# A change to a kernel

A Trainium2 kernel in Tile for eight cores. Each change is traced through the code before it is run; then its result is given, and at the end why.

## The inputs

From the reference program:

~~~python
D_MODEL = 1024
BATCH = 1
SEQ = 512
DEPTH = 2
N_A_LAYERS = DEPTH // 2
N_B_LAYERS = DEPTH - N_A_LAYERS
GDN_HEADS = 8
GDN_DK = 128
GDN_DV = 128
GDN_QK_WIDTH = GDN_HEADS * GDN_DK
GDN_V_WIDTH = GDN_HEADS * GDN_DV
GDN_CONV = 4
GDN_CHUNK = 64
GDN_IN_WIDTH = 2 * GDN_QK_WIDTH + 2 * GDN_V_WIDTH + 2 * GDN_HEADS
FOX_HEADS = 16
FOX_HD = 64
FOX_WIDTH = FOX_HEADS * FOX_HD
FOX_QBLOCK = 128
KV_WIDTH = 2 * FOX_WIDTH + FOX_HEADS
D_FF = int(math.ceil(8 * D_MODEL / 3 / 256) * 256)
RMS_EPS = 1e-6
kernel_name = "yoco_gdn_fox_hybrid"
_drawn_inputs = setup_float32
def setup_float32(seed: int = 0) -> dict:
    key = jax.random.key(0)
    ks = jax.random.split(key, 20)
    f32 = jnp.float32
    def w(k, shape, fan_in):
        return jax.random.normal(k, shape, f32) * (fan_in ** -0.5)
    def gain(k, shape):
        return 1.0 + 0.1 * jax.random.normal(k, shape, f32)
    x = jax.random.normal(ks[0], (BATCH, SEQ, D_MODEL), f32)
    a_init = jax.random.uniform(ks[9], (N_A_LAYERS, GDN_HEADS), f32, 1.0, 16.0)
    dt = jnp.exp(jax.random.uniform(ks[10], (N_A_LAYERS, GDN_HEADS), f32, math.log(1e-3), math.log(0.1)))
    return {
        "x": x,
        "pre_mix_norm": gain(ks[1], (DEPTH, D_MODEL)),
        "post_mix_norm": gain(ks[2], (DEPTH, D_MODEL)),
        "pre_ffn_norm": gain(ks[3], (DEPTH, D_MODEL)),
        "post_ffn_norm": gain(ks[4], (DEPTH, D_MODEL)),
        "w_ffn_in": w(ks[5], (DEPTH, D_MODEL, 2 * D_FF), D_MODEL),
        "w_ffn_out": w(ks[6], (DEPTH, D_FF, D_MODEL), D_FF),
        "gdn_w_in": w(ks[7], (N_A_LAYERS, D_MODEL, GDN_IN_WIDTH), D_MODEL),
        "gdn_conv": w(ks[8], (N_A_LAYERS, GDN_CONV, 2 * GDN_QK_WIDTH + GDN_V_WIDTH), GDN_CONV),
        "gdn_a_log": jnp.log(a_init),
        "gdn_dt_bias": dt + jnp.log(-jnp.expm1(-dt)),
        "gdn_out_norm": gain(ks[11], (N_A_LAYERS, GDN_DV)),
        "gdn_w_out": w(ks[12], (N_A_LAYERS, GDN_V_WIDTH, D_MODEL), GDN_V_WIDTH),
        "kv_norm": gain(ks[13], (D_MODEL,)),
        "w_kv": w(ks[14], (D_MODEL, KV_WIDTH), D_MODEL),
        "b_forget": 2.0 + 0.5 * jax.random.normal(ks[15], (FOX_HEADS,), f32),
        "fox_w_q": w(ks[16], (N_B_LAYERS, D_MODEL, FOX_WIDTH), D_MODEL),
        "fox_w_o": w(ks[17], (N_B_LAYERS, FOX_WIDTH, D_MODEL), FOX_WIDTH),
    }
def setup_float32(seed=0):
    import zlib
    import numpy as np
    out = dict(_drawn_inputs(seed))
    spreads = {}
    factors = {}
    for name, (base, spread) in spreads.items():
        noise = np.random.default_rng([zlib.crc32(name.encode()), seed]).standard_normal(out[name].shape)
        drawn = base * np.exp(spread * noise) if base else spread * noise
        out[name] = __import__('jax').numpy.asarray(drawn.astype(out[name].dtype))
    for name, factor in factors.items():
        out[name] = (out[name] * factor).astype(out[name].dtype)
    return out
def setup_inputs():
    return {k: jnp.asarray(v).astype(jnp.bfloat16) for k, v in setup_float32(0).items()}
~~~

## The kernel

This version passes the check below. Parts that the changes do not touch are left out, as marked.

~~~python
import math
import ml_dtypes
import numpy as np
import concourse.bass as bass
from concourse import mybir
CORES = [list(range(8))]
ALU = mybir.AluOpType
DepClass = mybir.DependencyClass
ACTF = mybir.ActivationFunctionType
AX = mybir.AxisListType.X
BF = mybir.dt.bfloat16
F32 = mybir.dt.float32
EPS = 1e-6
NEG = -1e30
LEVELS = [1, 2, 4, 8, 16, 32, 64]
# ... lines 16 to 24 left out
def _constants():
# ... lines 26 to 28 left out
    for s in LEVELS:
# ... lines 30 to 34 left out
def kernel(tc, ins, outs):
    nc = tc.nc
    out = outs[0]
    PE, V, S, G, Q = nc.tensor, nc.vector, nc.scalar, nc.gpsimd, nc.sync
# ... lines 39 to 42 left out
    with tc.sbuf_pool(name="sb", bufs=1) as pool, tc.sbuf_pool(name="wk", bufs=2) as work, tc.sbuf_pool(name="one", bufs=1) as one, tc.psum_pool(name="pa", bufs=4) as pa, tc.psum_pool(name="pb", bufs=4) as pb:
        def sb(name, shape, dt=BF):
            return pool.tile(shape, dt, name=name)
        def wk(tag, shape, dt=BF):
            return work.tile(shape, dt, name=tag, tag=tag)
        turn = [0]
        def bank(which=None, bf=False):
            if which is None:
                which = turn[0]
                turn[0] ^= 1
            shape, dt = ([128, 1024], BF) if bf else ([128, 512], F32)
            return (pb.tile(shape, dt, name="psb", tag="psb") if which else pa.tile(shape, dt, name="psa", tag="psa"))
        def bankb(which=None):
            return bank(which, True)
        xs = wk("hg", [128, 4, 1024])
        for b in range(4):
            Q.dma_start(out=xs[:, b, :], in_=ins["x"][0][b * 128:(b + 1) * 128])
        identt = sb("identt", [128, 128])
        S.dma_start(out=identt[:], in_=id_d[:, :])
        ident = identt[:]
        rows = sb("rows", [128, 128])
        S.dma_start(out=rows[0:16], in_=ins["pre_mix_norm"][:, :].rearrange("l (k p) -> (l k) p", p=128))
        pid = Q.partition_id()
        win = ins["gdn_w_in"][0].rearrange("(k p) c -> p k c", p=128)
        wqkvz = sb("wqkvz", [128, 8, 512])
        def load_w(j):
            Q.dma_start(out=wqkvz[:, :, j * 128:(j + 1) * 128], in_=win[:, :, bass.ds(pid * 128 + j * 1024, 128)])
# ... lines 70 to 73 left out
        gsc = sb("gsc", [128, 2])
        Q.dma_start(out=gsc[:, 0:1], in_=ins["gdn_a_log"][:, :].partition_broadcast(128).rearrange("q a b -> q (a b)"))
        Q.dma_start(out=gsc[:, 1:2], in_=ins["gdn_dt_bias"][:, :].partition_broadcast(128).rearrange("q a b -> q (a b)"))
# ... lines 77 to 83 left out
        maskB = cb[:, 128:256]
        lmask = [cb[:, 256 + 64 * i:320 + 64 * i] for i in range(7)]
        o1 = 256 + 64 * 7
        m1t = cb[:, o1:o1 + 64]
        trib = cb[:, o1 + 64:o1 + 192]
        for j in (0, 2, 3):
            load_w(j)
        for i, nm in enumerate(["post_mix_norm", "pre_ffn_norm", "post_ffn_norm"]):
            Q.dma_start(out=rows[16 * i + 16:16 * i + 32], in_=ins[nm][:, :].rearrange("l (k p) -> (l k) p", p=128))
        Q.dma_start(out=rows[64:72], in_=ins["kv_norm"][:].rearrange("(k p) -> k p", p=128))
# ... lines 94 to 120 left out
        wo = one.tile([128, 8, 1024], BF, name="wo", tag="wo")
        Q.dma_start(out=wo[:], in_=ins["fox_w_o"][0].rearrange("(k p) c -> p k c", p=128))
        def order(after, before, cls=DepClass.NoSync):
            tc.add_manual_dep(after.ins, before.ins.name, mybir.DependencyInfo(cls, mybir.DependencyReason.DATA), reason="order")
        acts, tables = [], []
        def act(*a, **kw):
            i = S.activation(*a, **kw)
            if tables:
                order(i, tables[-1])
            acts.append(i)
            return i
        def table(name):
            t = S.preload_act_table_set(name)
            for i in acts:
                order(t, i)
            if tables:
                order(t, tables[-1])
            acts.clear()
            tables.append(t)
        LNEXP, SILU = "natural_log_exp_and_others", "silu_and_others"
        table(LNEXP)
        epst = sb("epst", [128, 2], F32)
        V.memset(epst[:, 0:1], EPS)
        V.memset(epst[:, 1:2], math.log(128.0 ** -0.5))
        eps = epst[:, 0:1]
        onesb_t = sb("onesb", [128, 128])
        V.memset(onesb_t[:], 1.0)
        onesb = onesb_t[:]
        onesf_t = sb("onesf", [128, 128], F32)
        V.memset(onesf_t[:], 1.0)
        onesf = onesf_t[:]
        cpad = sb("cpad", [128, 3, 515])
        V.memset(cpad[:, :, 0:3], 0.0)
        normf = sb("normf", [128, 72], F32)
        def nbc(i):
            return normf[:, i * 8:i * 8 + 8].unsqueeze(2).to_broadcast([128, 8, 64])
        PRE_MIX, POST_MIX, PRE_FFN, POST_FFN, KVN = 0, 2, 4, 6, 8
        def v3(t):
            return t[:].rearrange("p (k t) -> p k t", k=8)
        def ch(i):
            return slice(i * 128, (i + 1) * 128)
        def all_gather(dst, src, pattern="R p k t -> S p k (R t)"):
            with tc.collective(replica_groups=CORES, shared_outs=[dst], sems=1) as cc:
                (s,) = cc.sems
                inc = cc.remote_dma_broadcast_einops(dst, src, remote_sem=s, repeat=pattern)
                cc.wait_inc(s, inc, acquire=[dst])
        def all_to_all(dst, src):
            with tc.collective(replica_groups=CORES, shared_outs=[dst], sems=1) as cc:
                (s,) = cc.sems
                inc = cc.remote_dma_broadcast_einops(dst, src, remote_sem=s, rearrange="R p S f -> S p R f")
                cc.wait_inc(s, inc, acquire=[dst])
        def rstd_of(src, tag):
            sq = wk("sq", [128, 512])
            act(sq[:], src, ACTF.Square)
            ss = bank()
            for k in range(8):
                PE.matmul(ss[:, 0:64], onesb, sq[:, k * 64:(k + 1) * 64], start=(k == 0), stop=(k == 7))
            rs = wk("rs", [128, 64], F32)
            act(rs[:], ss[:, 0:64], ACTF.Ln, bias=eps, scale=1.0 / 1024)
            act(rs[:], rs[:], ACTF.Exp, scale=-0.5)
            return rs
        def residual(xin, fps, wi, name):
            fw = wk("fw", [128, 512], F32)
            V.tensor_tensor(v3(fw), v3(fps), nbc(wi), ALU.mult)
            rs = rstd_of(fps[:], name)
            V.tensor_tensor(v3(fw), v3(fw), rs[:].unsqueeze(1).to_broadcast([128, 8, 64]), ALU.mult)
            xo = sb(name, [128, 512], F32)
            V.tensor_tensor(xo[:], fw[:], xin[:], ALU.add)
            return xo
        def normed(xin, wi, name):
            h = sb(name, [128, 512])
            rs = rstd_of(xin[:], name)
            if wi is None:
                V.tensor_tensor(v3(h), v3(xin), rs[:].unsqueeze(1).to_broadcast([128, 8, 64]), ALU.mult)
            else:
                xw = wk("xw", [128, 512], F32)
                V.tensor_tensor(v3(xw), v3(xin), nbc(wi), ALU.mult)
                V.tensor_tensor(v3(h), v3(xw), rs[:].unsqueeze(1).to_broadcast([128, 8, 64]), ALU.mult)
            return h
        def gathered(h, name):
# ... lines 201 to 335 stand in the diff
        U = sb("U", [128, 512])
# ... lines 337 to 447 stand in the diff
                if i == 0:
# ... lines 449 to 483 stand in the diff
        bff = sb("bff", [128, 2], F32)
        V.tensor_copy(bff[:], bfg[:])
        xtp = bankb(1)
        for k in range(8):
            PE.transpose(xtp[:, k * 64:(k + 1) * 64], xq[:, ch(k)], ident[0:64, 0:64])
        x0 = sb("x0", [128, 512], F32)
        V.tensor_copy(x0[:], xtp[:, 0:512])
        def out_proj(o_, w_, name):
            oall = sb(name, [128, 8, 64])
            all_to_all(oall[:], v3(o_))
            p_ = bank()
            for c in range(8):
                for h in range(8):
                    PE.matmul(p_[:, c * 64:(c + 1) * 64], w_[:, h, c * 128:(c + 1) * 128], oall[:, h, :], start=(h == 0), stop=(h == 7))
            return p_
        def ffn(l, xin, wpre, wpost, name):
            h = normed(xin, wpre, "h" + name)
            hT = gathered(h, "hg" + name)
            ac = one.tile([128, 3, 512], BF, name="act", tag="act")
            table(SILU)
            for m, (f0, fn) in enumerate(FT):
                gp, up_ = bank(), bank()
                for p_, off in ((gp, 0), (up_, 352)):
                    for k in range(8):
                        PE.matmul(p_[0:fn, :], wgu[l][:, k, off + f0:off + f0 + fn], hT[:, k, :], start=(k == 0), stop=(k == 7))
                sg = wk("sg", [128, 512])
                act(sg[0:fn], gp[0:fn, :], ACTF.Silu)
                V.tensor_tensor(ac[0:fn, m, :], sg[0:fn], up_[0:fn, :], ALU.mult)
            table(LNEXP)
            fp = bank()
            for pc in range(4):
                fs = one.tile([128, 8, 128], BF, name="fs%d" % pc, tag="fs%d" % pc)
                fr = one.tile([128, 8, 128], BF, name="fr%d" % pc, tag="fr%d" % pc)
                for c2 in range(2):
                    c = pc * 2 + c2
                    p_ = bank()
                    for m, (f0, fn) in enumerate(FT):
                        PE.matmul(p_[:], w2[l][0:fn, m, c * 128:(c + 1) * 128], ac[0:fn, m, :], start=(m == 0), stop=(m == 2))
                    (V.tensor_copy if c2 == 0 else S.copy)(fs[:, :, c2 * 64:(c2 + 1) * 64], tok3(p_[:]))
                all_to_all(fr[:], fs[:])
                for r in range(8):
                    PE.matmul(fp[:, pc * 128:(pc + 1) * 128], ident, fr[:, r, :], start=(r == 0), stop=(r == 7))
            return residual(xin, fp, wpost, "x" + name)
        mixA = out_proj(og, wout, "oallA")
        x1 = residual(x0, mixA, POST_MIX, "x1")
        x2 = ffn(0, x1, PRE_FFN, POST_FFN, "A")
        for k in range(8):
            V.tensor_scalar(wk_[:, k, :], wk_[:, k, :], normf[:, 64 + k:65 + k], None, ALU.mult)
            V.tensor_scalar(wv_[:, k, :], wv_[:, k, :], normf[:, 64 + k:65 + k], None, ALU.mult)
            V.tensor_scalar(wf_[:, k, :], wf_[:, k, :], normf[:, 64 + k:65 + k], None, ALU.mult)
            V.tensor_scalar(wq_[:, k, :], wq_[:, k, :], normf[:, 8 + k:9 + k], None, ALU.mult)
        ka = [sb("ka%d" % h, [128, 512]) for h in range(2)]
        qa = [sb("qa%d" % h, [128, 512]) for h in range(2)]
        for h in range(2):
            G.memset(ka[h][:], 0.0)
            G.memset(qa[h][:], 1.0)
        xh = normed(x2, None, "xh")
        hB = gathered(xh, "hB")
        fps = bank()
        for j in range(4):
            for k in range(8):
                PE.matmul(fps[:, 2 * j:2 * j + 2], hB[:, k, j * 128:(j + 1) * 128], wf_[:, k, :], start=(k == 0), stop=(k == 7))
        fl = sb("fl", [128, 4, 8], F32)
        fv, fa, ff = [fl[:, i, :].rearrange("p (j h) -> p j h", h=2) for i in range(3)]
        V.tensor_tensor(fv, fps[:, 0:8].rearrange("p (j h) -> p j h", h=2), bff[:].unsqueeze(1).to_broadcast([128, 4, 2]), ALU.add)
        act(fl[:, 1, :], fl[:, 0, :], ACTF.Abs)
        act(fl[:, 1, :], fl[:, 1, :], ACTF.Exp, scale=-1.0)
        act(fl[:, 1, :], fl[:, 1, :], ACTF.Ln, bias=1.0)
        V.scalar_tensor_tensor(fl[:, 2, :], fl[:, 0, :], 0.0, fl[:, 1, :], ALU.min, ALU.subtract)
        cps = bank()
        for j in range(4):
            PE.matmul(cps[:, 2 * j:2 * j + 2], tri, ff[:, j, :], start=True, stop=(j == 0))
            for jj in range(j):
                PE.matmul(cps[:, 2 * j:2 * j + 2], onesf, ff[:, jj, :], start=False, stop=(jj == j - 1))
        nck = sb("nck", [128, 8], F32)
        V.tensor_scalar(nck[:], cps[:, 0:8], -1.0, None, ALU.mult)
        spl = sb("spl", [128, 8, 3])
        rem = sb("rem", [128, 8], F32)
        V.tensor_copy(spl[:, :, 0], nck[:])
        V.tensor_tensor(rem[:], nck[:], spl[:, :, 0], ALU.subtract)
        V.tensor_copy(spl[:, :, 1], rem[:])
        V.tensor_tensor(rem[:], rem[:], spl[:, :, 1], ALU.subtract)
        V.tensor_copy(spl[:, :, 2], rem[:])
        augp = bank()
        for h in range(2):
            a0 = 64 - 64 * h
            for j in range(4):
                PE.matmul(augp[a0:a0 + 3, ch(j)], spl[:, 2 * j + h, :], ident, start=True, stop=True)
            V.tensor_copy(ka[h][a0:a0 + 3, :], augp[a0:a0 + 3, :])
        kp, qp2 = bank(), bank()
# ... lines 574 to 577 left out
        for h in range(2):
            hs = slice(64 * h, 64 * h + 64)
            V.tensor_copy(ka[h][hs, :], kp[hs, :])
            act(qa[h][hs, :], qp2[hs, :], ACTF.Copy, scale=0.125)
        vp = bank()
        for j in range(4):
            for k in range(8):
                PE.matmul(vp[:, ch(j)], hB[:, k, j * 128:(j + 1) * 128], wv_[:, k, :], start=(k == 0), stop=(k == 7))
# ... lines 586 to 589 left out
        for i in range(4):
            for h in range(2):
                n = 128 * (i + 1)
                sp = bank()
                PE.matmul(sp[:, 0:n], qa[h][:, ch(i)], ka[h][:, 0:n], start=True, stop=False)
                PE.matmul(sp[:, ch(i)], ident, maskA, start=False, stop=True)
                V.tensor_reduce(mx[:, 2 * i + h:2 * i + h + 1], sp[:, 0:n], AX, ALU.max)
                V.tensor_scalar(Dm[:, h, ch(i)], ident, mx[:, 2 * i + h:2 * i + h + 1], -1.0, ALU.mult, ALU.mult)
        pT = [[sb("pT%d%d" % (h, j), [128, 512 - 128 * j]) for j in range(4)] for h in range(2)]
        for j in range(4):
            for h in range(2):
                n = 512 - 128 * j
                tp = bank()
                PE.matmul(tp[:, 0:n], ka[h][:, ch(j)], qa[h][:, 128 * j:512], start=True, stop=False)
                PE.matmul(tp[:, 0:n], onesb, Dm[:, h, 128 * j:512], start=False, stop=False)
                PE.matmul(tp[:, 0:128], ident, maskB, start=False, stop=True)
                act(pT[h][j][:], tp[:, 0:n], ACTF.Exp)
        po, psu = bank(), bank()
        for h in range(2):
            hs = slice(64 * h, 64 * h + 64)
            for j in range(4):
                PE.matmul(po[hs, 128 * j:512], va[:, j, hs], pT[h][j][:], start=(j == 0), stop=(j == 3))
            for j in range(4):
                PE.matmul(psu[hs, 128 * j:512], onesb[:, 0:64], pT[h][j][:], start=(j == 0), stop=(j == 3))
        lns = wk("lnr", [128, 512], F32)
        act(lns[:], psu[:], ACTF.Ln)
        rns = wk("lnr", [128, 512], F32)
        act(rns[:], lns[:], ACTF.Exp, scale=-1.0)
        of = sb("of", [128, 512])
        V.tensor_tensor(of[:], po[:], rns[:], ALU.mult)
# ... lines 620 to 624 left out
        xo = bankb()
        for k in range(8):
            a0 = 64 * (k // 4)
            PE.transpose(xo[a0:a0 + 64, (k % 4) * 128:(k % 4) * 128 + 128], xb[:, k * 64:(k + 1) * 64], ident)
        fo = sb("fo", [128, 512])
        V.tensor_copy(fo[:], xo[:, 0:512])
        fa_ = wk("hg", [128, 8, 512])
        all_gather(fa_[:], fo[:], "R p f -> S p R f")
        for hf in range(2):
            Q.dma_start(out=out[0].rearrange("(r t) d -> t r d", r=8)[:, :, hf * 512:(hf + 1) * 512], in_=fa_[64 * hf:64 * hf + 64, :, :])
~~~

## The check

Each version is built for the chip and then run in the instruction-level simulator with its race detector on. The run must end, and the outputs must be finite and agree with the reference within bounds. A version can fail by a data race, a semaphore race, a deadlock, NaN or inf, wrong values, a read of memory that it has not written, or a refusal by the build. The simulator fills memory that was never written with NaN and refuses most reads of bytes that still belong to an earlier tile. Tile gives a tile its slot at its first write; tiles of one tag take their slots in the order in which the code first writes them, while other ready work may be reordered; a deadlock over slots is found when the kernel is built.

## Change 1, to the kernel above

~~~diff
--- before.py
+++ after.py
@@ -201,135 +201,176 @@
             t = wk("hg", [128, 8, 512])
             all_gather(t[:], v3(h))
             return t
+        def tok3(ap):
+            return ap.rearrange("p (r t) -> p r t", r=8)
+        def half(t, s, which):
+            return t.rearrange("p (n two s) -> p n two s", two=2, s=s)[:, :, which, :]
+        def ns(ap, s):
+            return ap.rearrange("p (n s) -> p n s", s=s)
+        def bc128(c):
+            return c.to_broadcast([128, 128])
+        def colb(c):
+            return c.unsqueeze(2).to_broadcast([128, 4, 128])
         zz = sb("zz", [128, 512])
         V.memset(zz[:], 0.0)
+        Ws = [[sb("W%d_%d" % (i, j), [128, 256]) for i in range(1, 7)] for j in range(2)]
+        for i in range(6):
+            for j in range(2):
+                G.memset(Ws[j][i][:], 0.0)
         def warm(n):
             for _ in range(n):
                 w_ = bank(1)
                 PE.matmul(w_[:], zz[:, 0:128], zz[:], start=True, stop=True)
-        warm(12)
-        nps = bankb(1)
-        PE.transpose(nps[:, 0:16], rows[0:16, :], ident[0:16, 0:16])
-        V.tensor_copy(normf[:, 0:16], nps[:, 0:16])
-        ssx = sb("ssx", [128, 4, 4], F32)
+        manual = tc.manual_schedule(engines={mybir.EngineType.PE, mybir.EngineType.Activation, mybir.EngineType.DVE})
+        manual.__enter__()
         junk = [one.tile([128, 512], BF, name="junk%d" % i, tag="junk%d" % i) for i in range(2)]
         hA = wk("hg", [128, 8, 512])
-        for hf in range(2):
-            tps = [bankb(0) for _ in range(2)]
+        ssx = sb("ssx", [128, 4, 4], F32)
+        identft = sb("identf", [128, 128], F32)
+        identf = identft[:]
+        V.tensor_copy(identf, ident)
+        T = [sb("T%d" % i, [128, 256]) for i in range(2)]
+        X = [sb("X%d" % i, [128, 256]) for i in range(2)]
+        def stats(b):
+            act(junk[0][:], xs[:, b, 0:512], ACTF.Square, accum_out=ssx[:, 0, b:b + 1])
+            V.tensor_tensor_reduce(junk[1][:], xs[:, b, 512:1024], xs[:, b, 512:1024], 1.0, 0.0, ALU.mult, ALU.add, ssx[:, 1, b:b + 1])
+        def xpose(hf, tps):
             for b in (2 * hf, 2 * hf + 1):
-                sa, sv, rr = [ssx[:, i, b:b + 1] for i in range(3)]
-                act(junk[0][:], xs[:, b, 0:512], ACTF.Square, accum_out=sa)
-                V.tensor_tensor_reduce(junk[1][:], xs[:, b, 512:1024], xs[:, b, 512:1024], 1.0, 0.0, ALU.mult, ALU.add, sv)
-                V.tensor_scalar(sv, sv, 1.0 / 1024, EPS, ALU.mult, ALU.add)
-                act(rr, sa, ACTF.Ln, bias=sv, scale=1.0 / 1024)
-                act(rr, rr, ACTF.Exp, scale=-0.5)
-                V.tensor_scalar(xs[:, b, :], xs[:, b, :], rr, None, ALU.mult)
                 for k in range(8):
                     c0 = (k % 4) * 256 + (b % 2) * 128
                     PE.transpose(tps[k // 4][:, c0:c0 + 128], xs[:, b, ch(k)], ident)
-            for k in range(8):
+        def evac(hf, tps):
+            for k in (0, 4, 1, 5, 2, 6, 3, 7):
                 src = tps[k // 4][:, (k % 4) * 256:(k % 4) * 256 + 256]
                 dst = hA[:, k, hf * 256:hf * 256 + 256]
                 if k < 4:
                     V.tensor_scalar(dst, src, normf[:, k:k + 1], None, ALU.mult)
                 else:
                     act(dst, src, ACTF.Copy, scale=normf[:, k:k + 1])
-        def tok3(ap):
-            return ap.rearrange("p (r t) -> p r t", r=8)
+        warm(5)
+        nps = bankb(1)
+        PE.transpose(nps[:, 0:16], rows[0:16, :], ident[0:16, 0:16])
+        stats(0)
+        V.tensor_copy(normf[:, 0:16], nps[:, 0:16])
+        tps0 = [bankb(0) for _ in range(2)]
+        xpose(0, tps0)
+        evac(0, tps0)
+        tps1 = [bankb(0) for _ in range(2)]
+        xpose(1, tps1)
+        stats(1)
+        evac(1, tps1)
+        stats(2)
+        stats(3)
+        rr = ssx[:, 2, :]
+        V.tensor_tensor(rr, ssx[:, 0, :], ssx[:, 1, :], ALU.add)
+        act(rr, rr, ACTF.Ln, bias=eps, scale=1.0 / 1024)
+        act(rr, rr, ACTF.Exp, scale=-0.5)
+        def proj(j, which):
+            p_ = bank(which)
+            def mms(ks):
+                for k in ks:
+                    PE.matmul(p_[:], wqkvz[:, k, ch(j)], hA[:, k, :], start=(k == 0), stop=(k == 7))
+            return p_, mms
+        kproj, kmm = proj(1, 0)
+        kmm(range(8))
         cps_ = bankb(1)
         PE.transpose(cps_[:, 0:13], rowc[0:13, :], ident[0:13, 0:13])
         ctf = sb("ctf", [128, 13], F32)
         V.tensor_copy(ctf[:], cps_[:, 0:13])
         onf = ctf[:, 12:13]
+        cdiag = sb("cdiag", [128, 12, 128])
+        for j in (4, 5, 6, 7):
+            V.tensor_scalar(cdiag[:, j, :], ident, ctf[:, j:j + 1], None, ALU.mult)
+        for j in (0, 1, 2, 3, 8, 9, 10, 11):
+            G.tensor_scalar(cdiag[:, j, :], ident, ctf[:, j:j + 1], None, ALU.mult)
+        rsp = bank(0)
+        for i in range(4):
+            PE.matmul(rsp[:, ch(i)], bc128(rr[:, i:i + 1]), identf, start=True, stop=True)
+        rsb = sb("rsb", [128, 512], F32)
+        act(rsb[:], rsp[:], ACTF.Copy)
         ba = bank(1)
         for j in range(4):
             for k in range(8):
                 PE.matmul(ba[:, 2 * j:2 * j + 2], hA[:, k, ch(j)], wba[:, k, :], start=(k == 0), stop=(k == 7))
-        def proj(j):
-            p_ = bank(j != 1)
-            for k in range(8):
-                PE.matmul(p_[:], wqkvz[:, k, ch(j)], hA[:, k, :], start=(k == 0), stop=(k == 7))
-            return p_
-        kproj = proj(1)
-        cdiag = sb("cdiag", [128, 12, 128])
-        for j in (4, 5, 6, 7, 0, 1, 2, 3, 8, 9, 10, 11):
-            (V if j // 4 == 1 else G).tensor_scalar(cdiag[:, j, :], ident, ctf[:, j:j + 1], None, ALU.mult)
+        gsf = sb("gsf", [128, 4], F32)
+        V.tensor_copy(gsf[:, 0:2], gsc[:])
+        act(gsf[:, 2:3], gsf[:, 0:1], ACTF.Exp)
+        nega, dtb = gsf[:, 2:3], gsf[:, 1:2]
+        bav = ba[:, 0:8].rearrange("p (j c) -> p c j", c=2)
+        sm = sb("sm", [128, 18, 4], F32)
+        vv = sm[:, 0:2, :]
+        sp2 = sm[:, 2:4, :]
+        spb, spa = sm[:, 2, :], sm[:, 3, :]
+        g, lnb, beta, nG, eG, ekd, egl, be, Gc, Gb = [sm[:, i, :] for i in range(6, 16)]
+        V.tensor_tensor(vv, bav, rr.unsqueeze(1).to_broadcast([128, 2, 4]), ALU.mult)
+        V.tensor_scalar(vv[:, 0, :], vv[:, 0, :], -1.0, None, ALU.mult)
+        V.tensor_scalar(vv[:, 1, :], vv[:, 1, :], dtb, None, ALU.add)
+        act(sp2, vv, ACTF.Abs)
+        act(sp2, sp2, ACTF.Exp, scale=-1.0)
+        act(sp2, sp2, ACTF.Ln, bias=1.0)
+        V.tensor_tensor(cpad[:, 1, 3:515], kproj[:], rsb[:], ALU.mult)
         trif = sb("trif", [128, 128], F32)
-        G.tensor_copy(trif[:], trib)
+        V.tensor_copy(trif[:], trib)
         tri = trif[:]
-        identft = sb("identf", [128, 128], F32)
-        G.tensor_copy(identft[:], ident)
-        identf = identft[:]
+        V.scalar_tensor_tensor(sp2, vv, 0.0, sp2, ALU.max, ALU.add)
+        V.tensor_scalar(g, spa, nega, -1.0, ALU.mult, ALU.mult)
+        V.tensor_scalar(lnb, spb, -1.0, None, ALU.mult)
+        qproj, qmm = proj(0, 1)
+        qmm(range(3))
         def conv(j, which):
             p_ = bank(which)
             for i in range(4):
                 PE.matmul(p_[:], cdiag[:, 4 * j + i, :], cpad[:, j, i:i + 512], start=(i == 0), stop=(i == 3))
             return p_
-        def sigm(src, name):
-            e = wk("sg_e", [128, 512], F32)
-            act(e[:], src, ACTF.Exp, scale=-1.0)
-            act(e[:], e[:], ACTF.Ln, bias=1.0)
-            sg = wk("sg_s", [128, 512])
-            act(sg[:], e[:], ACTF.Exp, scale=-1.0)
-            return sg
-        def conv_silu(j, p_, which, halves=1):
-            V.tensor_copy(cpad[:, j, 3:515], p_[:])
-            c_ps = conv(j, which)
-            sg = sigm(c_ps[:], "sg%d" % j)
-            c_ = sb("cv%d" % j, [128, 512])
-            V.tensor_tensor(c_[:], c_ps[:], sg[:], ALU.mult)
-            return c_
-        def l2n(c_, j, which):
-            sq = wk("sq", [128, 512])
-            V.tensor_tensor(sq[:], c_[:], c_[:], ALU.mult)
-            p_ = bank(which)
-            PE.matmul(p_[:], onesb, sq[:], start=True, stop=True)
-            lnr = wk("lnr", [128, 512], F32)
-            act(lnr[:], p_[:], ACTF.Ln, bias=eps)
-            rn = wk("rn", [128, 512])
-            if j == 0:
-                act(rn[:], lnr[:], ACTF.Exp, scale=-0.5, bias=epst[:, 1:2])
-            else:
-                act(rn[:], lnr[:], ACTF.Exp, scale=-0.5)
-            t = sb("qk%d" % j, [128, 512])
-            V.tensor_tensor(t[:], c_[:], rn[:], ALU.mult)
-            return t
-        ck = conv_silu(1, kproj, 0)
-        gsf = sb("gsf", [128, 4], F32)
-        V.tensor_copy(gsf[:, 0:2], gsc[:])
-        act(gsf[:, 2:3], gsf[:, 0:1], ACTF.Exp)
-        V.tensor_scalar(gsf[:, 2:3], gsf[:, 2:3], -1.0, None, ALU.mult)
-        nega, dtb = gsf[:, 2:3], gsf[:, 1:2]
-        bav = ba[:, 0:8].rearrange("p (j c) -> p c j", c=2)
-        sm = sb("sm", [128, 16, 4], F32)
-        vv = sm[:, 0:2, :]
-        sp2 = sm[:, 2:4, :]
-        y2 = sm[:, 4:6, :]
-        spb, spa = sm[:, 2, :], sm[:, 3, :]
-        g, lnb, beta, nG, eG, ekd, egl, be = [sm[:, i, :] for i in range(6, 14)]
-        V.tensor_scalar(vv[:, 0, :], bav[:, 0, :], -1.0, None, ALU.mult)
-        V.tensor_scalar(vv[:, 1, :], bav[:, 1, :], dtb, None, ALU.add)
-        act(sp2, vv, ACTF.Abs)
-        act(sp2, sp2, ACTF.Exp, scale=-1.0)
-        act(sp2, sp2, ACTF.Ln, bias=1.0)
-        V.scalar_tensor_tensor(sp2, vv, 0.0, sp2, ALU.max, ALU.add)
-        V.tensor_scalar(g, spa, nega, None, ALU.mult)
-        V.tensor_scalar(lnb, spb, -1.0, None, ALU.mult)
+        sg_ = {}
+        def sig1(src, n):
+            sg_[n] = (wk("sg_e", [128, 512], F32), wk("sg_s", [128, 512]))
+            act(sg_[n][0][:], src, ACTF.Exp, scale=-1.0)
+        def sig2(n):
+            act(sg_[n][0][:], sg_[n][0][:], ACTF.Ln, bias=1.0)
+        def sig3(n):
+            act(sg_[n][1][:], sg_[n][0][:], ACTF.Exp, scale=-1.0)
+            return sg_[n][1]
+        convk = conv(1, 0)
         gps = bank(1)
         PE.matmul(gps[:, 0:4], tri, g, start=True, stop=True)
         PE.matmul(gps[:, 4:8], onesf, g, start=True, stop=True)
+        V.tensor_tensor(Gb, gps[:, 0:4], lnb, ALU.add)
         V.tensor_scalar(nG, gps[:, 0:4], -1.0, None, ALU.mult)
-        def bc128(c):
-            return c.to_broadcast([128, 128])
+        V.tensor_copy(Gc, gps[:, 0:4])
+        V.tensor_tensor(ekd, gps[:, 4:8], nG, ALU.add)
+        qmm(range(3, 5))
+        sig1(convk[:], "k")
+        sig2("k")
         growb = bank(0)
         for i in range(4):
-            PE.matmul(growb[:, ch(i)], bc128(g[:, i:i + 1]), tri, start=True, stop=False)
-            PE.matmul(growb[:, ch(i)], bc128(lnb[:, i:i + 1]), identf, start=False, stop=False)
+            PE.matmul(growb[:, ch(i)], bc128(Gb[:, i:i + 1]), identf, start=True, stop=False)
             PE.matmul(growb[:, ch(i)], ident, maskB, start=False, stop=True)
+        sgk = sig3("k")
+        ck = sb("cv1", [128, 512])
+        V.tensor_tensor(ck[:], convk[:], sgk[:], ALU.mult)
+        sqk = wk("sq", [128, 512])
+        V.tensor_tensor(sqk[:], ck[:], ck[:], ALU.mult)
+        qmm(range(5, 8))
         decTb = sb("decTb", [128, 512])
         for i in range(4):
             act(decTb[:, ch(i)], growb[:, ch(i)], ACTF.Exp, bias=nG[:, i:i + 1])
-        kT = l2n(ck, 1, 0)
+        vproj, vmm = proj(2, 1)
+        vmm(range(0, 4))
+        V.tensor_tensor(cpad[:, 0, 3:515], qproj[:], rsb[:], ALU.mult)
+        for i in range(2):
+            for t in (T, X):
+                V.tensor_copy(t[i][:].rearrange("p (i c) -> p i c", i=2), ident.unsqueeze(1).to_broadcast([128, 2, 128]))
+        kn = bank(0)
+        PE.matmul(kn[:], onesb, sqk[:], start=True, stop=True)
+        vmm(range(4, 8))
+        lnr = wk("lnr", [128, 512], F32)
+        act(lnr[:], kn[:], ACTF.Ln, bias=eps)
+        rnk = wk("rn", [128, 512])
+        act(rnk[:], lnr[:], ACTF.Exp, scale=-0.5)
+        kT = sb("kT", [128, 512])
+        V.tensor_tensor(kT[:], ck[:], rnk[:], ALU.mult)
+        convq = conv(0, 1)
         kkp = bank(0)
         for i in range(4):
             PE.matmul(kkp[:, ch(i)], kT[:, ch(i)], kT[:, ch(i)], start=True, stop=True)
@@ -337,111 +378,171 @@
         for g2 in range(2):
             gs = slice(256 * g2, 256 * g2 + 256)
             V.tensor_tensor(U[:, gs], kkp[:, gs], decTb[:, gs], ALU.mult)
-        T = [sb("T%d" % i, [128, 256]) for i in range(2)]
-        X = [sb("X%d" % i, [128, 256]) for i in range(2)]
-        Ws = [[sb("W%d_%d" % (i, j), [128, 256]) for i in range(1, 7)] for j in range(2)]
-        for i in range(2):
-            for t in (T, X):
-                V.tensor_copy(t[i][:].rearrange("p (i c) -> p i c", i=2), ident.unsqueeze(1).to_broadcast([128, 2, 128]))
-        for i in range(6):
-            for j in range(2):
-                G.memset(Ws[j][i][:], 0.0)
-        def half(t, s, which):
-            return t.rearrange("p (n two s) -> p n two s", two=2, s=s)[:, :, which, :]
-        def ns(ap, s):
-            return ap.rearrange("p (n s) -> p n s", s=s)
-        for li, s in enumerate(LEVELS):
-            for j in range(2):
-                Tj, Xj = T[j], X[j]
-                wp = bank(0)
+        V.tensor_tensor(cpad[:, 2, 3:515], vproj[:], rsb[:], ALU.mult)
+        wps = {}
+        def stepA_pe(li, j):
+            s = LEVELS[li]
+            wp = wps[j] = bank(0)
+            for i in range(2):
+                r_ = half(ident if s == 1 else T[j][:, ch(i)], s, 0)
+                PE.matmul(ns(wp[:, i * 64:(i + 1) * 64], s), U[:, ch(2 * j + i)], r_, start=True, stop=True)
+        def stepA_dve(li, j):
+            s = LEVELS[li]
+            wp = wps[j]
+            if s == 1:
+                w1 = wk("w1", [128, 128])
+                V.tensor_tensor(w1[:].rearrange("p (i c) -> p i c", i=2), wp[:, 0:128].rearrange("p (i c) -> p i c", i=2),
+                                lmask[0].unsqueeze(1).to_broadcast([128, 2, 64]), ALU.mult)
+                V.tensor_tensor(half(T[j][:], 1, 0), half(T[j][:], 1, 0), w1[:].unsqueeze(2), ALU.add)
+                return
+            V.tensor_tensor(half(Ws[j][li - 1][:], s, 0).rearrange("p (i n) s -> p i n s", i=2), wp[:, 0:128].rearrange("p (i n s) -> p i n s", i=2, s=s),
+                            ns(lmask[li], s).unsqueeze(1).to_broadcast([128, 2, 64 // s, s]), ALU.mult)
+        def stepX1(j):
+            x1 = wk("x1", [128, 128])
+            V.tensor_tensor(x1[:].rearrange("p (i c) -> p i c", i=2), half(U[:, 256 * j:256 * j + 256], 1, 1).rearrange("p (i n) o -> p i (n o)", i=2),
+                            m1t.unsqueeze(1).to_broadcast([128, 2, 64]), ALU.mult)
+            V.tensor_tensor(half(X[j][:], 1, 1), half(X[j][:], 1, 1), x1[:].unsqueeze(2), ALU.add)
+        def stepB(li, j):
+            s = LEVELS[li]
+            W, Xj = Ws[j][li - 1], X[j]
+            if s != 64:
+                ut = bank(0)
                 for i in range(2):
-                    r_ = half(ident if s == 1 else Tj[:, ch(i)], s, 0)
-                    PE.matmul(ns(wp[:, i * 64:(i + 1) * 64], s), U[:, ch(2 * j + i)], r_, start=True, stop=True)
-                if s == 1:
-                    w1 = wk("w1", [128, 128])
-                    V.tensor_tensor(w1[:].rearrange("p (i c) -> p i c", i=2), wp[:, 0:128].rearrange("p (i c) -> p i c", i=2),
-                                    lmask[0].unsqueeze(1).to_broadcast([128, 2, 64]), ALU.mult)
-                    V.tensor_tensor(half(Tj[:], 1, 0), half(Tj[:], 1, 0), w1[:].unsqueeze(2), ALU.add)
-                    x1 = wk("x1", [128, 128])
-                    V.tensor_tensor(x1[:].rearrange("p (i c) -> p i c", i=2), half(U[:, 256 * j:256 * j + 256], 1, 1).rearrange("p (i n) o -> p i (n o)", i=2),
-                                    m1t.unsqueeze(1).to_broadcast([128, 2, 64]), ALU.mult)
-                    V.tensor_tensor(half(Xj[:], 1, 1), half(Xj[:], 1, 1), x1[:].unsqueeze(2), ALU.add)
-                    continue
-                W = Ws[j][li - 1]
-                V.tensor_tensor(half(W[:], s, 0).rearrange("p (i n) s -> p i n s", i=2), wp[:, 0:128].rearrange("p (i n s) -> p i n s", i=2, s=s),
-                                ns(lmask[li], s).unsqueeze(1).to_broadcast([128, 2, 64 // s, s]), ALU.mult)
-                if s != 64:
-                    ut = bank(0)
-                    for i in range(2):
-                        PE.matmul(ns(ut[:, i * 64:(i + 1) * 64], s), Xj[:, ch(i)], half(W[:, ch(i)], s, 0), start=True, stop=True)
-                    V.tensor_tensor(half(Tj[:], s, 0), half(Tj[:], s, 0), ns(ut[:, 0:128], s), ALU.add)
-                ux = bank(0)
-                for i in range(2):
-                    PE.matmul(ns(ux[:, i * 64:(i + 1) * 64], s), W[:, ch(i)], half(Xj[:, ch(i)], s, 1), start=True, stop=False)
-                    PE.matmul(ns(ux[:, i * 64:(i + 1) * 64], s), ident, half(Xj[:, ch(i)], s, 1), start=False, stop=True)
-                act(half(Xj[:], s, 1), ns(ux[:, 0:128], s), ACTF.Copy)
-        act(eG, gps[:, 0:4], ACTF.Exp)
-        act(egl, gps[:, 4:8], ACTF.Exp)
-        act(beta, lnb, ACTF.Exp)
-        V.tensor_tensor(ekd, gps[:, 4:8], nG, ALU.add)
-        act(ekd, ekd, ACTF.Exp)
-        V.tensor_tensor(be, beta, eG, ALU.mult)
-        vproj = proj(2)
-        vT = conv_silu(2, vproj, 1)
-        qproj = proj(0)
-        cq = conv_silu(0, qproj, 1)
-        qT = l2n(cq, 0, 1)
+                    PE.matmul(ns(ut[:, i * 64:(i + 1) * 64], s), Xj[:, ch(i)], half(W[:, ch(i)], s, 0), start=True, stop=True)
+                V.tensor_tensor(half(T[j][:], s, 0), half(T[j][:], s, 0), ns(ut[:, 0:128], s), ALU.add)
+            ux = bank(0)
+            for i in range(2):
+                PE.matmul(ns(ux[:, i * 64:(i + 1) * 64], s), W[:, ch(i)], half(Xj[:, ch(i)], s, 1), start=True, stop=False)
+                PE.matmul(ns(ux[:, i * 64:(i + 1) * 64], s), ident, half(Xj[:, ch(i)], s, 1), start=False, stop=True)
+            act(half(Xj[:], s, 1), ns(ux[:, 0:128], s), ACTF.Copy)
         grow2 = bank(1)
-        for i in range(4):
-            PE.matmul(grow2[:, ch(i)], bc128(g[:, i:i + 1]), tri, start=True, stop=False)
-            PE.matmul(grow2[:, ch(i)], ident, maskB, start=False, stop=True)
-        decT = sb("decT", [128, 512])
-        for i in range(4):
-            act(decT[:, ch(i)], grow2[:, ch(i)], ACTF.Exp, bias=nG[:, i:i + 1])
-        grow = bank(1)
-        for i in range(4):
-            PE.matmul(grow[:, ch(i)], bc128(g[:, i:i + 1]), tri, start=True, stop=True)
-        eGr = sb("eGr", [128, 512])
-        act(eGr[:], grow[:], ACTF.Exp)
-        qkp = bank(1)
-        for i in range(4):
-            PE.matmul(qkp[:, ch(i)], kT[:, ch(i)], qT[:, ch(i)], start=True, stop=True)
-        aqk = sb("aqk", [128, 512])
-        V.tensor_tensor(aqk[:], qkp[:], decT[:], ALU.mult)
-        qd = sb("qd", [128, 512])
-        G.tensor_tensor(qd[:], qT[:], eGr[:], ALU.mult)
-        ktp = bankb(1)
-        for i in range(4):
-            PE.transpose(ktp[:, ch(i)], kT[:, ch(i)], ident)
         rhs = sb("rhs", [128, 4, 256])
         kd = sb("kd", [128, 4, 128])
-        k3 = ktp[:, 0:512].rearrange("p (i d) -> p i d", i=4)
-        def colb(c):
-            return c.unsqueeze(2).to_broadcast([128, 4, 128])
-        V.tensor_tensor(rhs[:, :, 0:128], k3, colb(be), ALU.mult)
-        V.tensor_tensor(kd[:], k3, colb(ekd), ALU.mult)
-        vtp = bankb(1)
-        for i in range(4):
-            PE.transpose(vtp[:, ch(i)], vT[:, ch(i)], ident)
-        V.tensor_tensor(rhs[:, :, 128:256], vtp[:, 0:512].rearrange("p (i d) -> p i d", i=4), colb(beta), ALU.mult)
-        zproj = proj(3)
-        sgz = sigm(zproj[:], "sgz")
+        decT = sb("decT", [128, 512])
+        eGr = sb("eGr", [128, 512])
+        zs = sb("zs", [128, 512])
         gz = sb("gz", [128, 512])
-        V.scalar_tensor_tensor(gz[:], zproj[:], onf, sgz[:], ALU.mult, ALU.mult)
+        cq = sb("cv0", [128, 512])
+        vT = sb("cv2", [128, 512])
+        qT = sb("qT", [128, 512])
+        qd = sb("qd", [128, 512])
+        aqk = sb("aqk", [128, 512])
+        h = {}
+        def f_smalls():
+            act(eG, gps[:, 0:4], ACTF.Exp)
+            act(egl, gps[:, 4:8], ACTF.Exp)
+            act(beta, lnb, ACTF.Exp)
+            act(ekd, ekd, ACTF.Exp)
+            act(be, Gb, ACTF.Exp)
+        def f_grow2():
+            for i in range(4):
+                PE.matmul(grow2[:, ch(i)], bc128(Gc[:, i:i + 1]), identf, start=True, stop=True)
+            act(eGr[:], grow2[:], ACTF.Exp)
+        def f_grow2m():
+            h["g3"] = bank(1)
+            for i in range(4):
+                PE.matmul(h["g3"][:, ch(i)], bc128(Gc[:, i:i + 1]), identf, start=True, stop=False)
+                PE.matmul(h["g3"][:, ch(i)], ident, maskB, start=False, stop=True)
+        def f_dec():
+            for i in range(4):
+                act(decT[:, ch(i)], h["g3"][:, ch(i)], ACTF.Exp, bias=nG[:, i:i + 1])
+        def f_qmul():
+            V.tensor_tensor(cq[:], convq[:], sg_["q"][1][:], ALU.mult)
+            h["sqq"] = wk("sq", [128, 512])
+            V.tensor_tensor(h["sqq"][:], cq[:], cq[:], ALU.mult)
+        def f_qn():
+            h["qn"] = bank(1)
+            PE.matmul(h["qn"][:], onesb, h["sqq"][:], start=True, stop=True)
+        def f_qln():
+            h["lnq"] = wk("lnr", [128, 512], F32)
+            act(h["lnq"][:], h["qn"][:], ACTF.Ln, bias=eps)
+        def f_qex():
+            h["rnq"] = wk("rn", [128, 512])
+            act(h["rnq"][:], h["lnq"][:], ACTF.Exp, scale=-0.5, bias=epst[:, 1:2])
+        def f_qT():
+            V.tensor_tensor(qT[:], cq[:], h["rnq"][:], ALU.mult)
+            G.tensor_tensor(qd[:], qT[:], eGr[:], ALU.mult)
+        def f_qk():
+            h["qk"] = bank(1)
+            for i in range(4):
+                PE.matmul(h["qk"][:, ch(i)], kT[:, ch(i)], qT[:, ch(i)], start=True, stop=True)
+        def f_aqk():
+            V.tensor_tensor(aqk[:], h["qk"][:], decT[:], ALU.mult)
+        def f_ktp():
+            h["ktp"] = bankb(1)
+            for i in range(4):
+                PE.transpose(h["ktp"][:, ch(i)], kT[:, ch(i)], ident)
+        def k3():
+            return h["ktp"][:, 0:512].rearrange("p (i d) -> p i d", i=4)
+        def f_rhsk():
+            V.tensor_tensor(rhs[:, :, 0:128], k3(), colb(be), ALU.mult)
+        def f_kd():
+            V.tensor_tensor(kd[:], k3(), colb(ekd), ALU.mult)
+        def f_cv():
+            h["cv"] = conv(2, 1)
+        def f_vmul():
+            V.tensor_tensor(vT[:], h["cv"][:], sg_["v"][1][:], ALU.mult)
+        def f_vtp():
+            h["vtp"] = bankb(1)
+            for i in range(4):
+                PE.transpose(h["vtp"][:, ch(i)], vT[:, ch(i)], ident)
+        def f_rhsv():
+            V.tensor_tensor(rhs[:, :, 128:256], h["vtp"][:, 0:512].rearrange("p (i d) -> p i d", i=4), colb(beta), ALU.mult)
+        def f_z(a, b):
+            def f():
+                if a == 0:
+                    h["z"] = proj(3, 1)
+                h["z"][1](range(a, b))
+            return f
+        def f_zs():
+            V.tensor_tensor(zs[:], h["z"][0][:], rsb[:], ALU.mult)
+        def f_gz():
+            G.tensor_tensor(gz[:], zs[:], sg_["z"][1][:], ALU.mult)
+        fill = [
+            [lambda: sig1(convq[:], "q"), f_ktp, f_smalls],
+            [lambda: sig2("q"), f_cv, f_rhsk],
+            [lambda: sig3("q")],
+            [f_qmul, f_grow2m, f_z(0, 2)],
+            [lambda: sig1(h["cv"][:], "v"), f_kd],
+            [f_qn, lambda: sig2("v"), f_z(2, 4)],
+            [f_qln, f_z(4, 6)],
+            [f_qex, f_z(6, 8)],
+            [f_qT, lambda: sig3("v"), f_grow2],
+            [f_dec, f_vmul],
+            [f_qk, f_vtp, f_zs],
+            [f_aqk],
+            [f_rhsv, lambda: sig1(zs[:], "z")],
+            [lambda: sig2("z"), lambda: sig3("z"), f_gz],
+        ]
+        fill = iter(fill)
+        def filler():
+            for f in next(fill, []):
+                f()
+        stepA_pe(0, 0)
+        stepA_pe(0, 1)
+        stepA_dve(0, 0)
+        stepX1(0)
+        filler()
+        stepA_pe(1, 0)
+        stepA_dve(0, 1)
+        stepX1(1)
+        for li in range(1, 7):
+            stepA_dve(li, 0)
+            stepA_pe(li, 1)
+            filler()
+            stepB(li, 0)
+            stepA_dve(li, 1)
+            if li < 6:
+                stepA_pe(li + 1, 0)
+            filler()
+            stepB(li, 1)
+        filler()
         wu = sb("wu", [128, 4, 256])
         MT = sb("MT", [128, 2, 128])
         qe = sb("qe", [128, 512])
         og = sb("og", [128, 512])
         St = [None] * 3
-        def state(i):
-            sp = bank(0)
-            PE.matmul(sp[:, 0:128], kd[:, i, :], wu[:, i, 128:256], start=True, stop=(i == 0))
-            if i > 0:
-                PE.matmul(sp[:, 0:128], MT[:, i - 1, :], St[i - 1][:], start=False, stop=True)
-            s_ = sb("St%d" % i, [128, 128])
-            V.tensor_copy(s_[:], sp[:, 0:128])
-            St[i] = s_
-        for j in range(2):
+        def wu_of(j):
             for i in range(2):
                 p_ = bank(0)
                 PE.matmul(p_[:, 0:256], X[j][:, ch(i)], rhs[:, 2 * j + i, :], start=True, stop=True)
@@ -449,35 +550,58 @@
                     V.tensor_copy(wu[:, 2 * j + i, :], p_[:, 0:256])
                 else:
                     act(wu[:, 2 * j + i, :], p_[:, 0:256], ACTF.Copy)
-            if j == 0:
-                state(0)
+        def state(i):
+            sp = bank(1)
+            PE.matmul(sp[:, 0:128], kd[:, i, :], wu[:, i, 128:256], start=True, stop=(i == 0))
+            if i > 0:
+                PE.matmul(sp[:, 0:128], MT[:, i - 1, :], St[i - 1][:], start=False, stop=True)
+            s_ = sb("St%d" % i, [128, 128])
+            V.tensor_copy(s_[:], sp[:, 0:128])
+            St[i] = s_
+        def mt(j):
             c = 1 + j
             mp = bank(0)
             PE.matmul(mp[:, 0:128], wu[:, c, 0:128], kd[:, c, :], start=True, stop=True)
             V.scalar_tensor_tensor(MT[:, j, :], ident, egl[:, c:c + 1], mp[:, 0:128], ALU.mult, ALU.subtract)
-            state(c)
+        def qeff(lo, hi):
             qp = bank(0)
-            lo = 128 if j == 0 else 256
-            for i in ((1,) if j == 0 else (2, 3)):
+            for i in range(lo, hi):
                 PE.matmul(qp[:, ch(i)], wu[:, i, 0:128], aqk[:, ch(i)], start=True, stop=True)
-            V.tensor_tensor(qe[:, lo:256 * j + 256], qd[:, lo:256 * j + 256], qp[:, lo:256 * j + 256], ALU.subtract)
-            op = bank(0)
+            V.tensor_tensor(qe[:, 128 * lo:128 * hi], qd[:, 128 * lo:128 * hi], qp[:, 128 * lo:128 * hi], ALU.subtract)
+        def outs_a(j):
+            op = bank(1)
             for i in range(2 * j, 2 * j + 2):
                 o_ = slice((i - 2 * j) * 128, (i - 2 * j) * 128 + 128)
                 PE.matmul(op[:, o_], wu[:, i, 128:256], aqk[:, ch(i)], start=True, stop=(i == 0))
                 if i > 0:
                     PE.matmul(op[:, o_], St[i - 1][:], qe[:, ch(i)], start=False, stop=True)
-            gs = slice(256 * j, 256 * j + 256)
             sqo = wk("sqo", [128, 256])
             act(sqo[:], op[:, 0:256], ACTF.Square)
+            return op, sqo
+        def outs_b(j, op, sqo):
+            gs = slice(256 * j, 256 * j + 256)
             ssp = bank(1)
             PE.matmul(ssp[:, 0:256], onesb, sqo[:], start=True, stop=True)
             om = wk("om", [128, 256])
-            V.tensor_tensor(om[:], op[:, 0:256], gz[:, gs], ALU.mult)
+            V.scalar_tensor_tensor(om[:], op[:, 0:256], onf, gz[:, gs], ALU.mult, ALU.mult)
             lno = wk("lno", [128, 256], F32)
             act(lno[:], ssp[:, 0:256], ACTF.Ln, bias=eps, scale=1.0 / 128)
             act(lno[:], lno[:], ACTF.Exp, scale=-0.5)
             V.tensor_tensor(og[:, gs], om[:], lno[:], ALU.mult)
+        wu_of(0)
+        wu_of(1)
+        state(0)
+        mt(0)
+        mt(1)
+        state(1)
+        qeff(1, 2)
+        qeff(2, 4)
+        state(2)
+        oa = outs_a(0)
+        ob = outs_a(1)
+        outs_b(0, *oa)
+        outs_b(1, *ob)
+        manual.__exit__(None, None, None)
         nps2 = bankb(1)
         PE.transpose(nps2[:, 0:72], rows[0:72, :], ident[0:72, 0:72])
         V.tensor_copy(normf[:, 16:72], nps2[:, 16:72])
~~~

### Trace

**Step 1. Hunks in order.**
- Hunk 1, first part: helpers `tok3`, `half`, `ns`, `bc128` and `colb` move up, with the `Ws` tiles and their GpSimd memsets. `warm(12)` becomes `warm(5)`. A manual schedule opens for PE, Activation and DVE.
- Hunk 1, x path: `xs` is transposed unscaled, `evac` fills `hA`, and the statistics go to `ssx`. `rr` is computed once and spread by `rsp` into `rsb`, which scales each projection.
- Hunk 1, gates: `sm` grows to 18 rows, with new rows `Gc` and `Gb`. `gps`, `growb`, `decTb`, `kT`, `convq` and `kkp` are rearranged.
- Hunk 2: the level loop is split into `stepA_pe`, `stepA_dve`, `stepX1` and `stepB`. The rest of the chunk work becomes closures in `fill`, which `filler()` calls. Tiles `rhs`, `kd`, `decT`, `eGr`, `zs`, `gz`, `qT`, `qd` and `aqk` are made beforehand.
- Hunk 3: the tail becomes `wu_of`, `state`, `mt`, `qeff`, `outs_a` and `outs_b`, and then the manual schedule closes.

**Step 2. x path, first trips.** `evac(0, tps0)` reads `normf[:, k:k + 1]`. `V.tensor_copy(normf[:, 0:16], nps[:, 0:16])` comes earlier. `xpose(0, …)` writes blocks 0 and 1: for k=0, b=1 the column is 128, and for k=7, b=1 it is 3·256+128 = 896, ending at 1024. That fills the bf16 bank. `evac` with `hf=1` writes columns 256 to 511, so `hA` is complete before `kmm`. `stats` fills columns 0 to 3 of `ssx` rows 0 and 1 before `rr` adds them. Deferring the rstd is sound: the ones-by-diagonal product puts each token's `rr` in every partition of `rsb`, and `bav` gets `rr` per token. `eps` is set by a memset before the region.

**Step 3. Is the pa tag ever short of its 4 slots under fixed engine order?** `tps0` and `tps1` take 4. `kproj` needs one, and `evac(0)` has released two. `rsp` is released by its copy to `rsb`, and `kproj` by the `cpad[:, 1, …]` product. `convk` is released by `ck`, `growb` by the four `decTb` exponentials, `kn` by `lnr` and `kkp` by `U`. In the level loop at li=1 the live tiles at `stepB(1, 0)` are at most wp(1,0), wp(1,1), `ut` and `ux`, and wp(1,0) has been read by `stepA_dve(1, 0)` before `stepB(1, 0)`. A middle trip, li=3, has the same shape. At li=6 there is no `ut`. Each read that frees a slot precedes, on its own engine, anything that needs the later tile, so this tag closes.

**Step 4. Is the pb tag short?** `warm` tiles have no readers, `nps` and `cps_` are copied out, and `ba` is read by `vv`. Then come `qproj`, `gps`, `vproj` and `convq`: four tiles, with `qproj` read by `cpad[:, 0, …]` before `convq`. `vproj` is read before the first filler. From there, by filler number:
- 0: `ktp` joins `gps` and `convq`, and `f_smalls` finishes `gps`.
- 1: `cv` is added; the live tiles are `convq`, `ktp` and `cv`.
- 3: `f_qmul` ends `convq`; `g3` and `z` join `ktp` and `cv`, making four.
- 4: `f_kd` ends `ktp`.
- 5: `qn` makes four with `cv`, `g3` and `z`; it ends in filler 6.
- 8: `grow2`, made earlier but first written here, makes four.
- 9: `g3` and `cv` end.
- 10: `qk` and `vtp` join `z`.

Four is never exceeded, so no slot cycle appears.

**Step 5. Number of filler calls.** One call comes before the loop, two come per trip for li from 1 to 6, and one follows: 1 + 12 + 1 = 14. `fill` has 14 lists, so all run, in the list's order.

**Step 6. Does each closure read only what an earlier one wrote?** `f_rhsk` (1) needs `be`, which `f_smalls` (0) writes. `f_qmul` (3) needs `sg_["q"][1]`, which `sig3("q")` (2) writes. `f_qn` (5) needs `h["sqq"]`, from 3. `f_qln` (6) and `f_qex` (7) follow in order. Filler 8 is `[f_qT, lambda: sig3("v"), f_grow2]`. `f_qT` issues two instructions:
- `V.tensor_tensor(qT[:], cq[:], h["rnq"][:], ALU.mult)`, whose inputs come from 3 and 7;
- `G.tensor_tensor(qd[:], qT[:], eGr[:], ALU.mult)`, which reads all 512 columns of `eGr`.

Who writes `eGr`? `eGr = sb("eGr", [128, 512])` only makes the tile. The one write in the printed code is `act(eGr[:], grow2[:], ACTF.Exp)` inside `f_grow2`. That closure stands third in the same list, so its instructions are traced after the GpSimd product. No filler from 0 to 7 calls `f_grow2`.

**Step 7. Can ordering rescue it?** Dependencies are tracked from the traced order through tile accesses. A read traced before a write becomes a write-after-read edge: the Exp must wait for the GpSimd product, not the reverse. That GpSimd is outside the manual set does not help, because the edge still runs that way. The product needs only `qT`, which does not depend on `eGr`, so there is no cycle and no hang. `eGr` has its own name in the single-buffer pool, so no earlier `eGr` holds useful values. The read therefore meets bytes that this tile has never written, on every schedule.

**Step 8. Remaining closures.** `f_dec` (9) precedes `f_aqk` (11), and `f_vmul` (9) follows `sig3("v")` (8). `f_vtp` (10) follows `f_vmul`, `f_rhsv` (12) follows `f_vtp`, and `sig1(zs[:], "z")` (12) follows `f_zs` (10). `f_gz` (13) reads SBUF only, which is legal for GpSimd: the Trainium skill's PSUM page bars that engine from PSUM alone. The `sg_s` slots turn over in order: `k` is read into `ck` long before `v` is written.

**Step 9. Level arithmetic and the tail.** `Gb` = G + lnb with bias `nG` gives the same exponent as before, and `be` = exp(`Gb`) equals beta·eG. `ekd` is formed from `gps` before its Exp. In the tail, `qeff(1, 2)` and `qeff(2, 4)` read columns 128 to 511 of `qd`, so the bad product would reach `qe`, then `og`, then the output. `state(2)` uses `MT[:, 1, :]` and `St[1]`, both written before it. `outs_a(0)` and `outs_a(1)` use two pb slots and `outs_b` two more, four in all.

**Step 10. Weighing.** The only fault found is the read of `eGr` ahead of its only write, and it is certain whatever the schedule. It would be met at the GpSimd product itself, before any NaN could be seen in the output or any value compared. A read of never-written memory describes it most directly. The forecast is failure by an unwritten read.

Verdict before the run: it reads memory that it has not written, or goes out of bounds (chance of passing: 3 in 100).

### Result

The version read memory that it had not written, or went out of bounds.

~~~text
concourse.bass_interp.WorkerFailure: Worker process crashed during simulation: 1 (exit code 1), 2 (exit code 1), 3 (exit code 1), 4 (exit code 1), 5 (exit code 1), 6 (exit code 1), 7 (exit code 1), 8 (exit code 1)
Worker 1 raised RuntimeError: Attempt to read data for sbuf tensor eGr_461 (id: 71) accessed memory that's uninitialized
(The other workers' errors are in this exception's `raised`, and on stderr.)
~~~

## Trying a fix

Steps 6 and 7 found this fault: the message's uninitialized sbuf tensor `eGr_461` (id 71), reported by Worker 1, is the `eGr` that `f_qT` reads before `f_grow2` writes it. The repair traces `f_grow2` ahead of `f_qT`; filler 8 needs no other reordering.

~~~diff
--- before.py
+++ after.py
@@ -508,5 +508,5 @@
             [f_qln, f_z(4, 6)],
             [f_qex, f_z(6, 8)],
-            [f_qT, lambda: sig3("v"), f_grow2],
+            [lambda: sig3("v"), f_grow2, f_qT],
             [f_dec, f_vmul],
             [f_qk, f_vtp, f_zs],
~~~

The Exp into `eGr` is now traced before the GpSimd product, so the product waits for it. PE, Activation and DVE each keep their former order within filler 8, and `grow2` still takes the fourth pb slot after `f_qln` freed `qn`, so no slot cycle is added. The remaining risk is a second fault behind the first, in the later fillers or the tail, or values out of bounds. Recounting those lines shows none, so a pass is likely. Chance of passing: 88 in 100.

The patched version passed the check.

The run confirms that tracing the Exp into `eGr` ahead of the product removes the unwritten read, and no second fault appeared behind it; the patched version was not run on a chip. The patch cures the fault: the product now waits for a value it truly needs. It gives up no part of the change. Placing the product after the Exp inside `f_grow2` would serve too.

## Why change 1 failed

The deciding rule is the check's own, a read of memory the version has not written. Before the change, `act(eGr[:], grow[:], ACTF.Exp)` stood ahead of the same product in straight-line code, and that order protected it.

A chip would be harmed too (not run): by the code, `qd` would be formed from leftover bytes, and `qeff` carries its columns 128 to 511 into `qe` and `og`.

The trace in hindsight. The forecast was right, and the result confirms the read that it named. Steps 6 and 7 decided it, and they hold: step 6 asked who writes `eGr`, and step 7 gave the direction of the edge and found no cycle. The recount agrees with 1 + 12 + 1 = 14 filler calls against 14 lists, at most four live pb tiles, and columns 128 to 511 of `qd`. Step 2 misnames the product behind `rsb`: the code multiplies `rr`, broadcast over 128 columns, by the identity, though the values are those that the step gives. The deciding steps did not rest on left-out lines. The patched version changes only the order of one list, so its pass contradicts nothing in steps 3, 4 and 8.

To carry over. When straight-line code is cut into closures run from a list, follow each tile through the order of the calls and check that every write a reader needs is called before that reader, because Tile takes dependencies from that order.
